# A change to a kernel

A Trainium2 kernel in raw Bass. Each change is traced through the code before it is run; then its result is given, and at the end why.

## The inputs

From the reference program:

~~~python
D_MODEL = 1024
BATCH = 1
SEQ = 256
DEPTH = 2
N_HEADS = 8
HEAD_DIM = 64
QK_WIDTH = 2 * N_HEADS * HEAD_DIM
V_WIDTH = N_HEADS * 2 * HEAD_DIM
Q_BLOCK = 128
ATTN_SCALE = HEAD_DIM ** -0.5
CONV_WIDTH = 31
D_FF = 3584
N_EXPERTS = 8
TOP_K = 2
PLE_DIM = 256
N_EVEN = (DEPTH + 1) // 2
N_ODD = DEPTH // 2
NORM_EPS = 1e-6
LN_EPS = 1e-5
kernel_name = 'hybrid_diffattn_conformer_moe_ple'
~~~

The reference program's inputs, by name, type and shape:

~~~text
x: float32 [1, 256, 1024]
p: float32 [2, 1, 256, 256]
mix_norm_g: float32 [2, 1024]
ffn_norm_g: float32 [2, 1024]
attn_w_qkv: float32 [1, 1024, 3072]
attn_w_o: float32 [1, 1024, 1024]
attn_g_q: float32 [1, 2, 64]
attn_g_k: float32 [1, 2, 64]
attn_lam_q1: float32 [1, 64]
attn_lam_k1: float32 [1, 64]
attn_lam_q2: float32 [1, 64]
attn_lam_k2: float32 [1, 64]
attn_g_sub: float32 [1, 128]
conv_w_pw1: float32 [1, 1024, 2048]
conv_b_pw1: float32 [1, 2048]
conv_w_dw: float32 [1, 31, 1024]
conv_b_dw: float32 [1, 1024]
conv_ln_g: float32 [1, 1024]
conv_ln_b: float32 [1, 1024]
conv_w_pw2: float32 [1, 1024, 1024]
conv_b_pw2: float32 [1, 1024]
ffn_w_gate: float32 [1, 1024, 3584]
ffn_w_up: float32 [1, 1024, 3584]
ffn_w_down: float32 [1, 3584, 1024]
moe_w_router: float32 [1, 1024, 8]
moe_b_router: float32 [1, 8]
moe_w_gate: float32 [1, 8, 1024, 3584]
moe_w_up: float32 [1, 8, 1024, 3584]
moe_w_down: float32 [1, 8, 3584, 1024]
ple_w_proj: float32 [2, 256, 1024]
ple_norm_g: float32 [2, 1024]
ple_gate_norm_g: float32 [2, 1024]
ple_w_gate: float32 [2, 1024, 1024]
~~~

## The kernel

This version passes the check below. Parts that the changes do not touch are left out, as marked.

~~~python
from contextlib import ExitStack
import concourse.bass as bass
from concourse import mybir
F32 = mybir.dt.float32
F32R = mybir.dt.float32r
I32 = mybir.dt.int32
ACT = mybir.ActivationFunctionType
ALU = mybir.AluOpType
AX = mybir.AxisListType.X
P = 128
CW = 512
UNIT = 2 * CW
# ... lines 13 to 15 left out
CG = 32
RING = 14
SPLIT = 4
def program(nc, x, p, mix_norm_g, ffn_norm_g, attn_w_qkv, attn_w_o, attn_g_q, attn_g_k,
# ... lines 20 to 24 left out
    _, S, D = x.shape
    T = S // P
    KT = D // P
    FF = ffn_w_gate.shape[2]
    STEPS = FF // CW
    NE = moe_w_router.shape[2]
# ... lines 31 to 35 left out
    LIGHT = P // 2
    HW = CW // 2
    GW = 2 * CW
    GROUPS = 4
    EXTRA = P // 4
    QW = HW // 2
    NQ = 4
# ... lines 43 to 45 left out
    NENT = 2 * NE
# ... lines 47 to 59 left out
    U_MOE = U_PROJ1 + 2
# ... lines 61 to 65 left out
    with ExitStack() as ctx:
        def sb(name, shape, dt=F32, to=ctx):
            return to.enter_context(nc.sbuf_tensor(name, shape, dt))
        def sem(name):
            return ctx.enter_context(nc.semaphore(name))
# ... lines 71 to 78 left out
        ident = sb("identity", [P, P])
# ... lines 80 to 91 left out
        xel, sgl, hTl, selTl = overlay(
# ... lines 93 to 95 left out
        hrow, = overlay(("h_rows", [P, T, D], F32))
# ... lines 97 to 101 left out
        xehi, xelo, rows_g, rows_x = overlay(("job_act_hi", [P, KT, P], F32R), ("job_act_lo", [P, KT, P], F32R),
# ... lines 103 to 106 left out
        sg, hid, hThi, hTlo, ysb, sel, selg, selT = overlay(
# ... lines 108 to 111 left out
        _, hTf, _, selgl, _, hidl, sell = overlay(
# ... lines 113 to 119 left out
        _, ylo, yhi, _, selT_r = overlay(
            ("before_expert_out_lo", [P, 3 * T * CW], F32), ("expert_out_lo", [P, D], F32R),
            ("expert_out_hi", [P, D], F32R), ("before_one_hot_T_r", [P, 2 * T * P], F32), ("one_hot_T_r", [P, S], F32R))
        xe = sg[:, 1, :].rearrange("p (k n) -> p k n", k=KT)
# ... lines 124 to 143 left out
        ps = ctx.enter_context(nc.psum_tensor("psum", [P, 8, CW], F32))
# ... lines 145 to 245 left out
        rows_ready = sem("gathered_rows_ready")
        rows_done = sem("gathered_rows_done")
        extra_rows_ready = sem("extra_rows_ready")
        extra_rows_done = sem("extra_rows_done")
        xe_ready = sem("gather_ready")
# ... lines 251 to 266 left out
        xe_done = sem("gather_done")
        selg_done = sem("one_hot_gated_done")
        xehi_done = sem("gather_hi_done")
        xelo_done = sem("gather_lo_done")
        selT_ready = sem("one_hot_T_ready")
        selT_done = sem("one_hot_T_done")
        ylo_done = sem("expert_out_lo_done")
        y_done = sem("y_done")
        sc_ready = sem("scatter_ready")
        sc_done = sem("scatter_added")
        scl_ready = sem("extra_scatter_ready")
        scl_done = sem("extra_scatter_added")
        dve_seq = sem("dve_seq")
        act_seq = sem("act_seq")
        tile_done = sem("gate_tile_done")
        emb1_saved = sem("embedding_1_saved")
        emb1_in = sem("embedding_1_in")
# ... lines 284 to 290 left out
        def after(n, per, j):
            return n if j is None else j * per + n
# ... lines 293 to 297 left out
        DOWN = [24, 48, 72, 80]
        UNITS = [8, 8, 8, 4]
# ... lines 300 to 315 left out
            def add(self, ins):
                ins.then_inc(self.s, 1)
                self.n += 1
                return self.n
            def wait(self, n):
                self.eng.wait_ge(self.s, n)
            def step(self, ins):
                self.wait(self.add(ins))
        def raw(u):
            return ring[:, (u // 2) % RING, (u % 2) * UNIT:(u % 2 + 1) * UNIT]
# ... lines 326 to 333 left out
        def _(sp):
            def load(piece, src, j, kt=4):
                slot = piece % RING
                if piece >= RING:
                    sp.wait_ge(lo_done, after(2 * (piece - RING) + 2, JOB, j))
                dst = ring[:, slot, :].rearrange("p (t n) -> p t n", t=kt)
                sp.dma_start(dst, src).then_inc(piece_in[slot], 16)
# ... lines 341 to 344 left out
            def feed_forward(first, wg, wu, wd, j=None, proj=None):
                def rows(at, s):
# ... lines 347 to 377 left out
            def rows(at, wd, s, j):
# ... lines 379 to 392 left out
            def big_half(h, wg, wu, wd):
                first, j = U_MOE // 2, 1 + h
# ... lines 395 to 440 left out
            sp.wait_ge(rows_ready, after(2, 2, last))
# ... lines 442 to 451 left out
        def _(pool):
            pool.memset(ident[:, :], 0.0).then_inc(pool_seq, 1)
# ... lines 454 to 467 left out
            pool.dma_start(rbias[:, :], moe_b_router.broadcast_to([P, NE])).then_inc(late_in, 16)
            def embedding_inputs(i):
                pool.dma_start((pnat, pnat1)[i][:, :, :], p[i, 0].rearrange("(t p) d -> p t d", p=P)).then_inc(p_in, 16)
                if i:
                    pool.wait_ge(alo_done, 24)
                    pool.dma_start(ysb[:, :], ffn_norm_g[1:2, :].broadcast_to([P, D])).then_inc(g_in, 16)
# ... lines 474 to 484 left out
        def _(pe):
# ... lines 486 to 491 left out
            def linear_unit(u, i, banks, tiles, j=None, ah=ahi, al=alo):
                wait_unit(u, j)
                s = u % SPLIT
                for k in range(2):
                    kt = 2 * i + k
                    cols = slice(k * CW, (k + 1) * CW)
                    for t in range(tiles):
                        rows = slice(t * P, (t + 1) * P)
# ... lines 500 to 502 left out
            def linear_tiles(first, banks, j):
                for t in range(T):
                    rows = slice(t * P, (t + 1) * P)
# ... lines 506 to 517 left out
            def transpose_half(src, half, banks=4):
                for b in range(2):
                    bank = banks + 2 * half + b
# ... lines 521 to 595 left out
            pe.transpose(ps[:, 0, 0:NV], stage_v, ident[0:NV, 0:NV]).then_inc(vecsT_ready, 1)
# ... lines 597 to 600 left out
            for c in range(NQKV):
# ... lines 602 to 616 left out
                if c == 0:
# ... lines 618 to 620 left out
                    pe.transpose(ps[:, 6, P:2 * P], stage_t[1], ident[:, :]).then_inc(tapsT_ready, 1)
# ... lines 622 to 676 left out
            def p_part(u, j, k, t, banks):
                wait_unit(u + k, j)
                s = (u + k) % SPLIT
                for half in range(2):
                    rows, cols = slice(t * P, (t + 1) * P), slice(half * CW, (half + 1) * CW)
# ... lines 682 to 721 left out
            for c in range(4):
                pe.wait_ge(chunk_free, C_PW1 + c - 1)
                for i in range(4):
# ... lines 725 to 728 left out
                    for k in range(2):
                        kt = 2 * i + k
                        for b in range(4):
                            cols = slice(k * CW + b * P, k * CW + (b + 1) * P)
                            bank, at = 2 * (c % 2) + b // 2, (b % 2) * S
# ... lines 734 to 750 left out
            for ch in range(KT):
# ... lines 752 to 755 left out
                for k in range(TAPG):
                    for g in range(4):
                        rows = slice(g * CG, (g + 1) * CG)
# ... lines 759 to 771 left out
            for kt in range(KT):
# ... lines 773 to 775 left out
                for t in range(T):
                    rows = slice(t * P, (t + 1) * P)
                    for a in (ahi, alo):
                        last = pe.matmul(ps[:, 0, 2 * t * NE:2 * (t + 1) * NE], a[:, kt, rows], wr2[:, kt, :],
# ... lines 780 to 786 left out
            pe.matmul(ps[:, 1, 0:2 * NE], upper[:, :], m, start=True, stop=False, skip_group_check=True)
            pe.matmul(ps[:, 1, NE:2 * NE], ones[:, :], m[:, 0, :], start=False, stop=True,
                      skip_group_check=True).then_inc(cnt_ready, 1)
            for t in range(T):
                last = pe.matmul(ps[:, 3, 0:NE], ones[:, :], m[:, t, :], start=t == 0, stop=t == T - 1)
            last.then_inc(cnt_ready, 1)
            def gather_rows(slots, bank):
                if slots == LIGHT:
                    for t in range(T):
                        for half in range(2):
# ... lines 797 to 802 stand in the diff
                            last = pe.matmul(ps[:, bank + half, :], sel[:, t, :], hrow[:, t, half * CW:(half + 1) * CW],
                                             start=t == 0, stop=t == T - 1)
                        last.then_inc(rows_ready, 1)
            def gather_transpose(slots, bank, n, j):
                for half in range(1 if slots == LIGHT else 2):
                    pe.wait_ge(rows_done, after(n + (2 if slots == LIGHT else half + 1), 2, j))
                    for k in range(4):
                        last = pe.transpose(ps[:, bank + half, k * P:(k + 1) * P],
                                            rows_g[:, half, k * P:(k + 1) * P], ident[:, :])
                    last.then_inc(xe_ready, 2 if slots == LIGHT else 1)
            p_plain(1, 1).then_inc(lo_done, 2)
# ... lines 814 to 821 stand in the diff
                for t in range(T):
                    last = pe.transpose(ps[:, bank, t * P:(t + 1) * P], selg[:, t, :], ident[:, :])
                last.then_inc(selT_ready, 1)
            def next_rows(j, slots, bank=6):
                pe.wait_ge(selT_done, j + 1)
                pe.wait_ge(sel_done, j + 2)
                gather_rows(slots, bank)
            def full_scatter(half, t):
                tokens, cols = slice(t * P, (t + 1) * P), slice(half * CW, (half + 1) * CW)
                pe.matmul(ps[:, 2 + 2 * half + t, :], selT_r[:, tokens], yhi[:, cols], start=True, stop=False)
                pe.matmul(ps[:, 2 + 2 * half + t, :], selT_r[:, tokens], ylo[:, cols],
                          start=False, stop=True).then_inc(sc_ready, 1)
            def light_scatter(done, banks):
                pe.wait_ge(ylo_done, 2 * done + 2)
                for n in range(4):
                    t, rows = n // 2, slice(n % 2 * LIGHT, (n % 2 + 1) * LIGHT)
                    tokens = slice(t * P, (t + 1) * P)
# ... lines 839 to 848 stand in the diff
                    slot = (u // 2) % RING
                    pe.wait_ge(piece_in[slot],
# ... lines 851 to 872 stand in the diff
                            light_transpose(middle)
                        if s == 0 and unit == GATE[0] and i == 3 and pair is not None:
                            pe.wait_ge(scl_done, 4)
                            for half in range(2):
                                pe.wait_ge(ylo_done, 4 * pair + (half + 5))
                                for t in range(T):
                                    full_scatter(half, t)
# ... lines 880 to 893 stand in the diff
                pe.wait_ge(xe_done, j + 2)
                for s in range(GROUPS):
                    pe.wait_ge(gsilu_done, step(s))
                    if s == 2 and (last_job or between):
                        pe.wait_ge(selT_done, done + 1)
                    light_linear(GATE[s], s, 0, s - 1 if s else None)
                    if s == 0:
                        pe.wait_ge(sc_done, 4 * done + 4)
                    if s in (1, 2):
                        light_down(s - 1)
                    if s == 1:
                        if embedding:
                            pe.wait_ge(e_done, 2)
                        select_transpose(done, 2 if last_job else 6)
                    light_linear(UP[s], s, 1)
                if not (last_job or between):
# ... lines 910 to 912 left out
                if not (last_job or between):
                    gather_transpose(P, 6, 2, j)
                light_down(3)
                if between:
                    light_scatter(done, (1, 2, 3, 6))
                if last_job:
# ... lines 919 to 926 stand in the diff
                def wide_unit(u, hi, lo, banks, first, last):
                    wait_unit(u, j)
                    for half in range(2):
                        cols = slice(half * CW, (half + 1) * CW)
                        ins = three(ps[:, banks + half, :], hi, lo, whi[:, u % SPLIT, cols], wlo[:, u % SPLIT, cols],
                                    first, last)
                    ins.then_inc(unit_used, 1)
                def small_linear(unit, s, banks, middle=None):
                    for i in range(UNITS[s]):
                        if s < 3:
                            wide_unit(U_MOE + unit + i, xehi[:, i, :], xelo[:, i, :], banks, i == 0, i == KT - 1)
                        else:
                            linear_unit(U_MOE + unit + i, i, banks, 1, j, xehi, xelo)
                        if middle is not None and i == (3 if s < 3 else 0):
                            small_transpose(middle)
                        if s == 0 and unit == GATE[0] and i == 3:
                            light_scatter(j - 1, (4, 5, 3, 2))
# ... lines 944 to 949 left out
                def small_down(s):
                    pe.wait_ge(ghTlo_done, step(s + 1))
                    for kt in range(UNITS[s]):
# ... lines 953 to 955 left out
                        rows = slice(kt * P, (kt + 1) * P)
# ... lines 957 to 974 left out
            def big_half(h):
# ... lines 976 to 978 left out
                def wide_unit(unit, hi, lo, banks, first, last):
                    pe.wait_ge(big_lo_done, unit + 1)
                    s = (U_MOE + unit) % SPLIT
                    for half in range(2):
                        cols = slice(half * CW, (half + 1) * CW)
                        ins = three(ps[:, banks + half, :], hi, lo, whi[:, s, cols], wlo[:, s, cols], first, last)
                    ins.then_inc(unit_used, 1)
                def narrow_unit(unit, i, bank):
                    pe.wait_ge(big_lo_done, unit + 1)
# ... lines 988 to 1006 left out
                def extra_down(unit, s, kt):
                    pe.wait_ge(big_lo_done, unit + 1)
                    w = raw(U_MOE + unit)
                    per = UNITS[s] // NQ
# ... lines 1011 to 1045 left out
                def down_section(s):
                    pe.wait_ge(ghTlo_done, GROUPS + seen + s + 1)
                    def main(kt):
                        rows = slice(kt * P, (kt + 1) * P)
                        wide_unit(BDOWN[s] + kt, hThi_row[:, rows], hTlo_row[:, rows], 4,
# ... lines 1051 to 1055 left out
                def in_gate(s):
                    def behind(i):
                        if s == 0 and i == 0:
                            for t in range(T):
                                for q in range(NQ):
                                    ins = pe.matmul(ps[quarters[q], 7, 0:HW], sell[:, t, :],
                                                    hrow[:, t, q * HW:(q + 1) * HW], start=t == 0, stop=t == T - 1)
                            ins.then_inc(extra_rows_ready, 1)
                        if s == 0 and i == 2:
                            pe.wait_ge(extra_rows_done, 1)
                            for k in range(2):
                                ins = pe.transpose(ps[:, 7, k * P:(k + 1) * P], rows_x[:, k * P:(k + 1) * P], ident[:, :])
                            ins.then_inc(xel_ready, 1)
# ... lines 1069 to 1075 stand in the diff
                            pe.wait_ge(sc_done, 12)
                            pe.wait_ge(selg_done, 3)
                            pe.wait_ge(selgl_done, 1)
                            for t in range(T):
                                ins = pe.transpose(ps[:, 2, t * P:(t + 1) * P], selg[:, t, :], ident[:, :])
                            ins.then_inc(selT_ready, 1)
                            for t in range(T):
                                ins = pe.transpose(ps[:, 3, t * P:(t + 1) * P], selgl[:, t, :], ident[:, :])
# ... lines 1084 to 1101 left out
                for s in (one, two):
# ... lines 1103 to 1109 left out
                    linear_section(BUP[s], s, 2, HW, in_up(s))
                pe.wait_ge(sel_done, 3 + h)
                gather_rows(LIGHT, 1)
# ... lines 1113 to 1115 left out
                gather_transpose(LIGHT, 0, 2, 1 + h)
                down_section(two)
            def big_extra_scatter():
                pe.wait_ge(yl_done, 1)
                for half in range(2):
# ... lines 1121 to 1127 stand in the diff
            big_extra_scatter()
            pe.wait_ge(tab_done, 1)
            pairs, last = job_counts(pe)
            with pe.Fori(0, pairs) as i:
                light_job(2 * i + 3, pair=i)
                small_job(2 * i + 4)
            light_job(last, last_job=True, pair=pairs)
# ... lines 1135 to 1138 left out
        def _(act):
            def split_hi(u, j):
# ... lines 1141 to 1144 left out
                act.activation(whi[:, u % SPLIT, :], raw(u), ACT.Copy).then_inc(hi_done, 1)
            split = Splitter(split_hi)
            own = Order(act, act_seq)
            rows = [(V_MIX, mix_norm_g, 16), (V_FFN, ffn_norm_g, 16), (V_PLEG, ple_gate_norm_g, 16),
# ... lines 1149 to 1183 left out
            def qk_transposed(c):
                act.wait_ge(qkT_ready, c + 1)
                dst, gain = (qT, V_GQ) if c < 2 else (kT, V_GK)
# ... lines 1187 to 1191 left out
            for c in range(NQKV):
                q = U_QKV + 4 * c + 3
                pair = ps[:, 2 * (c % 2):2 * (c % 2) + 2, :]
                if c < 4:
# ... lines 1196 to 1199 left out
                    act.activation(xn[:, :, CW:D], pair, ACT.Square).then_inc(qk_sq, 1)
# ... lines 1201 to 1204 left out
                else:
                    split.to(q + 4)
                    act.wait_ge(unit_used, q + 1)
                    act.activation(v_sb[:, :, (c - 4) * CW:(c - 3) * CW], pair, ACT.Copy).then_inc(v_done, 1)
            act.activation(ident_r[:, :], ident[:, :], ACT.Copy)
            act.activation(mask_r[:, :], mask[:, :], ACT.Copy).then_inc(mask_r_done, 1)
            act.wait_ge(late_in, 16 * N_LATE)
            act.activation(wr2[:, :, 0:NE], wr[:, :, :], ACT.Copy).then_inc(wr_done, 1)
# ... lines 1213 to 1226 left out
            def head_out(h):
# ... lines 1228 to 1232 left out
                act.activation(xn[:, :, h * P:(h + 1) * P],
                               ps[:, 6 + h % 2, 0:S].rearrange("p (t n) -> p t n", t=T),
                               ACT.Copy).then_inc(o_done, 1)
            split.to(U_WO + 4)
            exps(0)
            for h in range(H):
# ... lines 1239 to 1243 left out
                act.activation(amixT[:, h % 2, :], ps[:, 4 + h % 2, 0:3 * P], ACT.Copy).then_inc(amT_done, 1)
# ... lines 1245 to 1250 left out
            def feed_forward(u0, n0, j, job):
                u = u0
                def hidden_hi(n):
                    act.wait_ge(hT_ready, after(n, STEPS, job))
                    act.activation(hThi[:, :, :], ps[:, 2:4, :], ACT.Copy).then_inc(hThi_done, 1)
# ... lines 1256 to 1282 left out
            act.activation(pThi[:, :, :], ps[:, 4, :].rearrange("p (k n) -> p k n", k=2),
                           ACT.Copy).then_inc(pThi_done, 1)
# ... lines 1285 to 1334 left out
            act.activation(xn[:, 1, S:2 * S], ps[:, 4, 0:S], ACT.Copy).then_inc(rbc_done, 1)
# ... lines 1336 to 1366 left out
            for b in range(KT):
# ... lines 1368 to 1370 left out
                if b % 2:
                    act.wait_ge(cs_done, b + 1)
                    act.activation(ahi[:, b - 1:b + 1, :], csq[:, b - 1:b + 1, :], ACT.Copy).then_inc(ahi_done, 1)
            split.to(U_PW2 + 6)
            act.wait_ge(pT_ready, 2)
            act.activation(pT1[:, :, :], ps[:, 7, :].rearrange("p (k n) -> p k n", k=2), ACT.Copy).then_inc(pThi_done, 1)
# ... lines 1377 to 1386 left out
            def gather_hi(n, j):
                for b in range(2):
                    act.wait_ge(xe_ready, after(n + b + 1, 2, j))
                    act.activation(xehi[:, 4 * b:4 * b + 4, :],
                                   ps[:, 6 + b, :].rearrange("p (k n) -> p k n", k=4),
                                   ACT.Copy).then_inc(xehi_done, 1)
            def rows_copy(slots, bank, n, j):
                if slots == LIGHT:
                    act.wait_ge(rows_ready, after(n + 2, 2, j))
                    act.activation(rows_g[:, 0, :], ps[:, bank, :], ACT.Copy).then_inc(rows_done, 2)
                else:
                    for half in range(2):
                        act.wait_ge(rows_ready, after(n + half + 1, 2, j))
                        act.activation(rows_g[:, half, :], ps[:, bank + half, :], ACT.Copy).then_inc(rows_done, 1)
            def gather_light(n, j, bank=7, last_alone=False):
                act.wait_ge(xe_ready, after(n + 2, 2, j))
# ... lines 1403 to 1429 stand in the diff
                    if s == 1:
                        act.wait_ge(selT_ready, done + 1)
                        act.activation((selT if last_job else selT_r)[:, :], ps[:, 2 if last_job else 6, 0:S],
                                       ACT.Copy).then_inc(selT_done, 1)
                if not (last_job or between):
                    rows_copy(P, 6, 2, j)
                hidden_T(3)
                if not (last_job or between):
                    gather_hi(2, j)
                if embedding:
                    act.wait_ge(emb1_saved, 16)
                if not last_job:
# ... lines 1442 to 1448 stand in the diff
                def step(n):
                    return after(GROUPS + n, GROUPS, j)
                def small_hi(s):
                    act.wait_ge(ghT_ready, step(s + 1))
                    n = UNITS[s] // 4
                    act.activation(hThi[:, 0:n, :], ps[:, 2:2 + n, :], ACT.Copy).then_inc(ghThi_done, 1)
                split.j, split.next = j, U_MOE + 4
                for s in range(GROUPS):
# ... lines 1457 to 1464 left out
                    if s == 1:
                        split.to(U_MOE + UP[1] + 3)
                        act.wait_ge(selT_ready, j + 1)
                        act.activation(selT_r[:, :], ps[:, 6, 0:S], ACT.Copy).then_inc(selT_done, 1)
# ... lines 1469 to 1475 left out
                for half in range(2):
                    act.activation(yhi[:, half * CW:(half + 1) * CW], ps[:, 4 + half, :],
                                   ACT.Copy).then_inc(y_done, 1)
            def big_half(h):
# ... lines 1480 to 1483 left out
                def small_hi(s):
                    act.wait_ge(ghT_ready, GROUPS + seen + s + 1)
                    n = UNITS[s] // 4
                    act.activation(hThi[:, 0:n, :], ps[:, 2:2 + n, :], ACT.Copy).then_inc(ghThi_done, 1)
                def extra_T(s):
                    act.wait_ge(lhT_ready, s + 1)
                    n = UNITS[s] // NQ
                    act.activation(hTl[:, 0:n, :], ps[:, 6, 0:n * P].rearrange("p (f n) -> p f n", f=n),
                                   ACT.Copy).then_inc(lhT_done, 1)
                for s in (one, two):
                    u, n = U_MOE + BGATE[s], UNITS[s]
                    if s == 0:
                        split.to(u + 5)
                        act.wait_ge(extra_rows_ready, 1)
                        act.activation(rows_x[:, :], ps[:, 7, 0:HW], ACT.Copy).then_inc(extra_rows_done, 1)
                        split.to(u + 7)
                        act.wait_ge(xel_ready, 1)
                        act.activation(xel[:, :, :].rearrange("p (q k) n -> p k q n", q=NQ),
                                       ps[:, 7, 0:KT * EXTRA].rearrange("p (k q n) -> p k q n", k=2, q=NQ),
                                       ACT.Copy).then_inc(xel_done, 1)
                    if s == 2:
                        split.to(u + 8)
                        act.wait_ge(selTl_ready, 1)
                        act.activation(selT_r[:, :], ps[:, 2, 0:S], ACT.Copy).then_inc(selT_done, 1)
                        act.activation(selTl[:, :], ps[:, 3, 0:S], ACT.Copy).then_inc(selTl_done, 1)
# ... lines 1509 to 1527 left out
                rows_copy(LIGHT, 1, 2, 1 + h)
                split.to(U_MOE + BDOWN[two] + 4)
                small_hi(two)
                extra_T(two)
# ... lines 1532 to 1538 stand in the diff
            act.wait_ge(unit_used, U_MOE + 3 * JOB)
            for half in range(2):
                act.activation(yhi[:, half * CW:(half + 1) * CW], ps[:, 4 + half, :],
                               ACT.Copy).then_inc(y_done, 1)
            act.wait_ge(tab_done, 1)
            pairs, last = job_counts(act)
            with act.Fori(0, pairs) as i:
                light_job(2 * i + 3)
                small_job(2 * i + 4)
            split.j = last
            light_job(last, last_job=True)
# ... lines 1550 to 1562 left out
        def _(dve):
            def split_lo(u, j):
                dve.wait_ge(hi_done, after(u + 1, JOB, j))
                dve.tensor_tensor(wlo[:, u % SPLIT, :], raw(u), whi[:, u % SPLIT, :].bitcast(F32),
                                  ALU.subtract).then_inc(lo_done, 1)
# ... lines 1568 to 1619 left out
            for c in range(NQKV):
                q = U_QKV + 4 * c + 3
                pair = ps[:, 2 * (c % 2):2 * (c % 2) + 2, :]
# ... lines 1623 to 1668 left out
            for h in range(H):
# ... lines 1670 to 1677 left out
                parts = (slice(0, P), slice(P, 3 * P))
# ... lines 1679 to 1715 left out
            def feed_forward(u0, n0, j, job):
# ... lines 1717 to 1728 left out
                def hidden_lo(n):
                    dve.wait_ge(hThi_done, after(n, STEPS, job))
                    dve.tensor_tensor(hTlo[:, :, :], ps[:, 2:4, :], hThi[:, :, :].bitcast(F32),
                                      ALU.subtract).then_inc(hTlo_done, 1)
# ... lines 1733 to 1748 left out
            dve.tensor_tensor(pTlo[:, :, :], ps[:, 4, :].rearrange("p (k n) -> p k n", k=2),
                              pThi[:, :, :].bitcast(F32), ALU.subtract).then_inc(pTlo_done, 1)
# ... lines 1751 to 1852 left out
            for b in range(4):
                pair = cy[:, 2 * b:2 * b + 2, :]
# ... lines 1855 to 1861 left out
            for b in range(4):
                dve.wait_ge(ahi_done, 20 + b + 1)
                dve.tensor_tensor(alo[:, 2 * b:2 * b + 2, :], csq[:, 2 * b:2 * b + 2, :],
                                  ahi[:, 2 * b:2 * b + 2, :].bitcast(F32), ALU.subtract).then_inc(alo_done, 1)
# ... lines 1866 to 1914 left out
            dve.tensor_tensor(small[:, 138:140], m12[:, 2:4], m12[:, 0:2], ALU.subtract).then_inc(r_step, 1)
# ... lines 1916 to 1925 left out
            own.step(dve.scalar_tensor_tensor(pos8, ps[:, 1, 0:2 * NE].rearrange("p (t e) -> p t e", t=T), FAR, pick,
                                              ALU.add, ALU.mult))
            own.step(dve.tensor_scalar(jpos[:, :, 0:1], pos8[:, :, 0:1], -FAR, None, ALU.add))
            def one_hot(col):
                for t in range(T):
                    ins = dve.tensor_scalar(sel[:, t, :], iota[:, :], jpos[:, t, col], None, ALU.is_equal)
                ins.then_inc(sel_done, 1)
            def one_hot_slots(col, slots):
                for t in range(T):
                    lanes = iota[:, 0:slots].unsqueeze(1).broadcast_to([P, P // slots, slots])
                    ins = dve.tensor_scalar(selg[:, t, :].rearrange("p (o n) -> p o n", n=slots), lanes,
                                            jpos[:, t, col], None, ALU.is_equal)
                ins.then_inc(selg_done, 1)
            def one_hot_gated(col, slots):
                for t in range(T):
                    lanes = iota[:, 0:slots].unsqueeze(1).broadcast_to([P, P // slots, slots])
                    ins = dve.tensor_scalar(selg[:, t, :].rearrange("p (o n) -> p o n", n=slots), lanes,
                                            jpos[:, t, col], jgate[:, t, col], ALU.is_equal, ALU.mult)
                ins.then_inc(selg_done, 1)
# ... lines 1945 to 1954 stand in the diff
            keymax, entries, over, pairs, need = (few[:, i:i + 1] for i in range(5))
            trow = piece(232, NCOL + 2)
            pos16, gate16 = ([piece(256 + 64 * i + 16 * t, NENT) for t in range(T)] for i in range(2))
            NJ = NCOL - 1
            grid = lambda i: piece(512 + i * 256, NJ * NENT).rearrange("p (c e) -> p c e", e=NENT)
# ... lines 1960 to 1977 stand in the diff
            own.step(dve.tensor_scalar(heavy, size, LIGHT + 0.5, None, ALU.is_gt))
            larger = piece(512, NENT * NENT).rearrange("p (e o) -> p e o", o=NENT)
            n = own.add(dve.tensor_tensor(larger, key16.unsqueeze(1).broadcast_to([P, NENT, NENT]),
                                          key16.unsqueeze(2).broadcast_to([P, NENT, NENT]), ALU.is_gt))
# ... lines 1982 to 1991 left out
            own.step(dve.tensor_scalar(alone, rank, pairs, 2.0, ALU.subtract, ALU.mult))
            own.step(dve.tensor_scalar(alone, alone, 2.0, None, ALU.add))
            own.step(dve.tensor_tensor(alone, alone, column, ALU.subtract))
# ... lines 1995 to 2027 left out
            def gather_lo(seen):
                for b in range(2):
                    dve.wait_ge(xehi_done, seen + (b + 1))
                    dve.tensor_tensor(xelo[:, 4 * b:4 * b + 4, :],
                                      ps[:, 6 + b, :].rearrange("p (k n) -> p k n", k=4),
                                      xehi[:, 4 * b:4 * b + 4, :].bitcast(F32),
                                      ALU.subtract).then_inc(xelo_done, 1)
# ... lines 2035 to 2037 left out
            def next_one_hot(j, col):
                dve.wait_ge(xe_ready, 2 * j + 2)
                one_hot(col)
            def scatter_add(j, banks, col, order=range(4)):
                for k in order:
                    half, t = (k % 2, k // 2) if banks[0] in (1, 4) else (k // 2, k % 2)
                    dve.wait_ge(sc_ready, 4 * j + k + 1)
# ... lines 2045 to 2053 stand in the diff
                    dve.wait_ge(y_done, 2 * done + (half + 1))
# ... lines 2055 to 2068 stand in the diff
                    dve.tensor_tensor(hid_row[:, 0:cols], sg_row[:, 0:cols], ps[:, 1, 0:cols],
                                      ALU.mult).then_inc(gh_done, 1)
                    if s == 2:
                        following()
                if gathered is not None:
                    gather_lo(gathered)
                if not between:
                    dve.wait_ge(lo_done, after(first + JOB, JOB, unit_job))
            def small_job(j):
                def step(n):
                    return after(GROUPS + n, GROUPS, j)
# ... lines 2080 to 2085 left out
                def small_lo(s):
                    n = UNITS[s] // 4
                    dve.wait_ge(ghThi_done, step(s + 1))
                    dve.tensor_tensor(hTlo[:, 0:n, :], ps[:, 2:2 + n, :], hThi[:, 0:n, :].bitcast(F32),
                                      ALU.subtract).then_inc(ghTlo_done, 1)
# ... lines 2091 to 2106 left out
            def split_big(u, j):
                dve.wait_ge(hi_done, U_MOE + JOB * j + u + 1)
                dve.tensor_tensor(wlo[:, (U_MOE + u) % SPLIT, :], raw(U_MOE + u),
                                  whi[:, (U_MOE + u) % SPLIT, :].bitcast(F32), ALU.subtract).then_inc(big_lo_done, 1)
            units = Splitter(split_big)
            def big_half(h):
# ... lines 2113 to 2128 left out
                def hidden_lo(s):
                    n = UNITS[s] // 4
                    dve.wait_ge(ghThi_done, GROUPS + seen + s + 1)
                    dve.tensor_tensor(hTlo[:, 0:n, :], ps[:, 2:2 + n, :], hThi[:, 0:n, :].bitcast(F32),
                                      ALU.subtract).then_inc(ghTlo_done, 1)
# ... lines 2134 to 2150 left out
            def big_extra_scatter():
# ... lines 2152 to 2154 left out
                for q in range(NQ):
                    rows = slice(q * EXTRA, (q + 1) * EXTRA)
                    ins = dve.tensor_copy(hid_row[rows, q * HW:(q + 1) * HW], ps[rows, 7, 0:HW])
# ... lines 2158 to 2163 left out
                    dve.tensor_tensor(cols, cols, ps[:, (2, 3, 6, 7)[k], :], ALU.add).then_inc(scl_done, 1)
            def first_following():
                next_one_hot(0, slice(2, 3))
                own.step(dve.tensor_scalar(extra_pos, jpos[:, :, 2], -float(P), None, ALU.add))
                for t in range(T):
# ... lines 2169 to 2178 stand in the diff
            scatter_add(0, (4, 5, 3, 2), slice(0, 1), range(2, 4))
            big_half(0)
            one_hot_slots(slice(1, 2), LIGHT)
            light_job(2, lambda: None, between=True)
            light_lo(1)
# ... lines 2184 to 2191 left out
            with dve.Fori(0, pairs) as i:
                j = 2 * i + 3
                one_hot_slots(bass.ds(j, 1), LIGHT)
                scatter_add(2 * i + 2, (2, 3, 4, 5), bass.ds(2 * i + 2, 1))
                light_job(j, lambda: next_one_hot(j, bass.ds(j + 1, 1)), 2 * i + 2)
# ... lines 2197 to 2208 left out
            for half in range(2):
                dve.wait_ge(sc_ready, 4 * last + (2 * half + 2))
# ... lines 2211 to 2245 left out
~~~

## The check

Each version is built for the chip and then run in the instruction-level simulator with its race detector on. The run must end, and the outputs must be finite and agree with the reference within bounds. A version can fail by a data race, a semaphore race, a deadlock, NaN or inf, wrong values, a read of memory that it has not written, or a refusal by the build. The simulator fills memory that was never written with NaN and refuses most reads of bytes that still belong to an earlier tile. The race detector takes semaphore waits and drains, with what follows from them, as order. Queue order serves between TensorE's matmuls and transposes, except in the row-tile case below; on another engine it does not order a compute instruction's write after an earlier compute instruction's read, whatever the distance. It also counts as data races, when nothing orders them, two engines on one PSUM bank and 32-partition quadrant, reads included; two matmuls from different row tiles of one tiling mode into one bank and quadrant; and two Pool instructions in which different Q7 cores both read or both write the same 16 partitions, the cores being counted from each operand's start partition. A wait on an engine's compute instruction covers its earlier compute instructions. Most reads of SBUF or PSUM bytes last written under another tensor's name are refused, padding included.

## Change 1, to the kernel above

~~~diff
--- before.py
+++ after.py
@@ -797,6 +797,12 @@
                             last = pe.matmul(ps[half * LIGHT:(half + 1) * LIGHT, bank, :], sel[:, t, 0:LIGHT],
                                              hrow[:, t, half * CW:(half + 1) * CW], start=t == 0, stop=t == T - 1)
                     last.then_inc(rows_ready, 2)
+                elif slots == EXTRA:
+                    for t in range(T):
+                        for q in range(NQ):
+                            last = pe.matmul(ps[q * EXTRA:(q + 1) * EXTRA, bank, 0:HW], sel[:, t, 0:EXTRA],
+                                             hrow[:, t, q * HW:(q + 1) * HW], start=t == 0, stop=t == T - 1)
+                    last.then_inc(rows_ready, 2)
                 else:
                     for half in range(2):
                         for t in range(T):
@@ -814,8 +820,11 @@
             pe.sem_inc(unit_used, 2)
             pe.wait_ge(hf_done, T)
             pe.wait_ge(sel_done, 1)
-            gather_rows(LIGHT, 2)
-            gather_transpose(LIGHT, 2, 0, None)
+            gather_rows(EXTRA, 2)
+            pe.wait_ge(rows_done, 2)
+            for k in range(2):
+                last = pe.transpose(ps[:, 2, k * P:(k + 1) * P], rows_x[:, k * P:(k + 1) * P], ident[:, :])
+            last.then_inc(xe_ready, 2)
             pe.sem_inc(ghT_ready, GROUPS)
             def select_transpose(j, bank=6):
                 pe.wait_ge(selg_done, j + 1)
@@ -839,10 +848,23 @@
                     pe.matmul(ps[:, banks[n], :], selT_r[rows, tokens], yhi[rows, 0:CW], start=True, stop=False)
                     pe.matmul(ps[:, banks[n], :], selT_r[rows, tokens], ylo[rows, 0:CW],
                               start=False, stop=True).then_inc(sc_ready, 1)
-            def light_job(j, last_job=False, pair=None, between=False, embedding=False):
+            def quarter_scatter(done, banks):
+                pe.wait_ge(ylo_done, 2 * done + 2)
+                for t in range(T):
+                    for q in range(NQ):
+                        rows, tokens, cols = slice(q * EXTRA, (q + 1) * EXTRA), slice(t * P, (t + 1) * P), q % 2 * HW
+                        dst = ps[:, banks[2 * t + q // 2], cols:cols + HW]
+                        pe.matmul(dst, selT_r[rows, tokens], yhi[rows, 0:HW], start=True, stop=False)
+                        ins = pe.matmul(dst, selT_r[rows, tokens], ylo[rows, 0:HW], start=False, stop=True)
+                        if q % 2:
+                            ins.then_inc(sc_ready, 1)
+            def light_job(j, last_job=False, pair=None, between=False, embedding=False, slots=LIGHT):
                 first = U_MOE + (HALF if between else 0)
                 unit_job, done = (1, 1) if between else (j, j)
-                halves = [slice(half * LIGHT, (half + 1) * LIGHT) for half in range(2)]
+                tiles = [slice(at, at + slots) for at in range(0, P, slots)]
+                parts = len(tiles)
+                width = UNIT // parts
+                acts = xe if slots == LIGHT else xel
                 def step(n):
                     return GROUPS + BETWEEN + n if between else after(GROUPS + n, GROUPS, j)
                 def wait_raw(u):
@@ -851,22 +873,23 @@
                                after(16 * (u // 2 // RING + 1), 16 * (JOB // 2 // RING), unit_job))
                 def wide_unit(u, lhs, bank, first, last):
                     wait_raw(u)
-                    for half in range(2):
-                        ins = pe.matmul(ps[halves[half], bank, :], lhs, raw(u)[:, half * CW:(half + 1) * CW],
+                    for g, rows in enumerate(tiles):
+                        ins = pe.matmul(ps[rows, bank, 0:width], lhs, raw(u)[:, g * width:(g + 1) * width],
                                         start=first, stop=last)
                     ins.then_inc(lo_done, 1)
                 def narrow_unit(u, i, bank):
                     wait_raw(u)
                     for k in range(2):
-                        for half in range(2):
-                            at = k * CW + half * HW
-                            ins = pe.matmul(ps[halves[half], bank, 0:HW], xe[:, 2 * i + k, :], raw(u)[:, at:at + HW],
+                        for g, rows in enumerate(tiles):
+                            n = CW // parts
+                            at = k * CW + g * n
+                            ins = pe.matmul(ps[rows, bank, 0:n], acts[:, 2 * i + k, :], raw(u)[:, at:at + n],
                                             start=i + k == 0, stop=i == 3 and k == 1)
                     ins.then_inc(lo_done, 1)
                 def light_linear(unit, s, bank, middle=None):
                     for i in range(UNITS[s]):
                         if s < 3:
-                            wide_unit(first + unit + i, xe[:, i, :], bank, i == 0, i == KT - 1)
+                            wide_unit(first + unit + i, acts[:, i, :], bank, i == 0, i == KT - 1)
                         else:
                             narrow_unit(first + unit + i, i, bank)
                         if i == 1 and middle is not None:
@@ -880,14 +903,14 @@
                             pe.sem_inc(unit_used, JOB)
                 def light_transpose(s):
                     pe.wait_ge(gh_done, step(s + 1))
-                    for f in range(UNITS[s] // 2):
+                    for f in range(UNITS[s] // parts):
                         last = pe.transpose(ps[:, 2, f * P:(f + 1) * P], hid_row[:, row_tile(f, s)], ident[:, :])
                     last.then_inc(ghT_ready, 1)
                 def light_down(s):
                     pe.wait_ge(ghThi_done, step(s + 1))
-                    per = UNITS[s] // 2
+                    per = UNITS[s] // parts
                     for kt in range(UNITS[s]):
-                        wide_unit(first + DOWN[s] + kt, hTf[:, kt % per, halves[kt // per]], 3,
+                        wide_unit(first + DOWN[s] + kt, hTf[:, kt % per, tiles[kt // per]], 3,
                                   s == 0 and kt == 0, s == 3 and kt == UNITS[3] - 1)
                 if pair is None:
                     pe.sem_inc(unit_used, JOB)
@@ -919,8 +942,8 @@
                     pe.wait_ge(y_done, 2 * done + 2)
                     for n in range(4):
                         t, half = n % 2, n // 2
-                        pe.matmul(ps[:, n, :], selT[halves[half], t * P:(t + 1) * P],
-                                  ysb[halves[half], 0:CW], start=True, stop=True).then_inc(sc_ready, 1)
+                        pe.matmul(ps[:, n, :], selT[tiles[half], t * P:(t + 1) * P],
+                                  ysb[tiles[half], 0:CW], start=True, stop=True).then_inc(sc_ready, 1)
             def small_job(j):
                 def step(n):
                     return after(GROUPS + n, GROUPS, j)
@@ -1069,7 +1092,7 @@
                         if s == 0 and i == 3:
                             pe.wait_ge(xel_done, 1)
                         if s == 0 and i == 3:
-                            light_scatter(0, (4, 5, 3, 2))
+                            quarter_scatter(0, (4, 5, 3, 2))
                         if s == 0 and i == UNITS[s] - 1:
                             pe.wait_ge(sc_done, 8)
                         if s == 2 and i == 3:
@@ -1121,7 +1144,7 @@
                     for t in range(T):
                         pe.matmul(ps[:, (2, 3, 6, 7)[2 * half + t], :], selTl[:, t * P:(t + 1) * P],
                                   hid_row[:, half * CW:(half + 1) * CW], start=True, stop=True).then_inc(scl_ready, 1)
-            light_job(0, embedding=True)
+            light_job(0, embedding=True, slots=EXTRA)
             big_half(0)
             light_job(2, between=True)
             big_half(1)
@@ -1403,27 +1426,31 @@
                 act.activation(xe.rearrange("p (h k) n -> p k h n", h=2),
                                ps[:, bank, :].rearrange("p (k h n) -> p k h n", k=4, h=2),
                                ACT.Copy).then_inc(xe_done, 1 if last_alone else 2)
-            rows_copy(LIGHT, 2, 0, None)
-            gather_light(0, None, 2)
+            act.wait_ge(rows_ready, 2)
+            act.activation(rows_x[:, :], ps[:, 2, 0:HW], ACT.Copy).then_inc(rows_done, 2)
+            act.wait_ge(xe_ready, 2)
+            act.activation(xel[:, :, :].rearrange("p (q k) n -> p k q n", q=NQ),
+                           ps[:, 2, 0:KT * EXTRA].rearrange("p (k q n) -> p k q n", k=2, q=NQ),
+                           ACT.Copy).then_inc(xe_done, 2)
             act.wait_ge(lo_done, U_PROJ1 + 2)
             embed_root(4, emb1)
             act.sem_inc(gsilu_done, GROUPS)
             act.sem_inc(ghThi_done, GROUPS)
-            def light_job(j, last_job=False, between=False, embedding=False):
+            def light_job(j, last_job=False, between=False, embedding=False, slots=LIGHT):
                 first = U_MOE + (HALF if between else 0)
                 unit_job, done = (1, 1) if between else (j, j)
                 def step(n):
                     return GROUPS + BETWEEN + n if between else after(GROUPS + n, GROUPS, j)
                 def hidden_T(s):
                     act.wait_ge(ghT_ready, step(s + 1))
-                    n = UNITS[s] // 2
+                    n = UNITS[s] * slots // P
                     act.activation(hTf[:, 0:n, :], ps[:, 2, 0:n * P].rearrange("p (f n) -> p f n", f=n),
                                    ACT.Copy).then_inc(ghThi_done, 1)
                 act.sem_inc(hi_done, JOB)
                 for s in range(GROUPS):
                     if s:
                         hidden_T(s - 1)
-                    cols = UNITS[s] * HW // 4
+                    cols = UNITS[s] * slots
                     act.wait_ge(lo_done, after(first + GATE[s] + UNITS[s], JOB, unit_job))
                     act.wait_ge(gh_done, step(s))
                     act.activation(sg_row[:, 0:cols], ps[:, 0, 0:cols], ACT.Silu).then_inc(gsilu_done, 1)
@@ -1442,7 +1469,8 @@
                     split.j, split.next = (2, U_MOE + HALF) if between else (j + 1, U_MOE)
                     split.to(split.next + 2)
                 act.wait_ge(lo_done, after(first + JOB, JOB, unit_job))
-                act.activation((ysb if last_job else yhi)[:, 0:CW], ps[:, 3, :], ACT.Copy).then_inc(y_done, 2)
+                width = UNIT * slots // P
+                act.activation((ysb if last_job else yhi)[:, 0:width], ps[:, 3, 0:width], ACT.Copy).then_inc(y_done, 2)
                 if not last_job:
                     split.to(split.next + 2)
             def small_job(j):
@@ -1532,7 +1560,7 @@
                 gather_light(2, 1 + h, 0, last_alone=h == 1)
                 split.to(U_MOE + BDOWN[two] + UNITS[two])
                 act.wait_ge(big_lo_done, BDOWN[two] + UNITS[two])
-            light_job(0, embedding=True)
+            light_job(0, embedding=True, slots=EXTRA)
             big_half(0)
             light_job(2, between=True)
             big_half(1)
@@ -1945,10 +1973,10 @@
             one_hot(slice(0, 1))
             dve.tensor_copy(jgate[:, :, 0:1], gate8[:, :, 0:1])
             own.step(dve.tensor_scalar(pos8, pos8, -FAR, None, ALU.add))
-            one_hot_slots(slice(0, 1), LIGHT)
+            one_hot_slots(slice(0, 1), EXTRA)
             def piece(at, n):
                 return scratch[:, at:at + n]
-            count, key, top8, cap, first64 = (piece(8 * i, NE) for i in range(5))
+            count, key, top8, cap, first32 = (piece(8 * i, NE) for i in range(5))
             size, key16, rank, exist, column, expert16 = (piece(48 + 16 * i, NENT) for i in range(6))
             off16, heavy, late, alone = (piece(160 + 16 * i, NENT) for i in range(4))
             few = piece(224, 8)
@@ -1960,18 +1988,18 @@
             by_entry = lambda v: v.unsqueeze(1).broadcast_to([P, NJ, NENT])
             iota_e, iota16 = iota[:, 0:NE], iota[:, 0:NENT]
             dve.wait_ge(cnt_ready, 2)
-            dve.tensor_scalar(first64, iota_e, 0.0, float(LIGHT), ALU.is_equal, ALU.mult)
+            dve.tensor_scalar(first32, iota_e, 0.0, float(EXTRA), ALU.is_equal, ALU.mult)
             dve.tensor_copy(expert16[:, 0:NE], iota_e)
             own.step(dve.tensor_copy(expert16[:, NE:NENT], iota_e))
-            own.step(dve.tensor_tensor(count, ps[:, 3, 0:NE], first64, ALU.subtract))
+            own.step(dve.tensor_tensor(count, ps[:, 3, 0:NE], first32, ALU.subtract))
             own.step(dve.scalar_tensor_tensor(key, count, float(NE), iota_e, ALU.mult, ALU.add))
             own.step(dve.reduce_max(keymax, key, AX))
             own.step(dve.tensor_scalar(top8, key, keymax, None, ALU.is_equal))
             own.step(dve.tensor_scalar(cap, top8, float(EXTRA), float(P), ALU.mult, ALU.add))
             dve.scalar_tensor_tensor(size[:, 0:NE], top8, -1000.0, count, ALU.mult, ALU.add)
             n = own.add(dve.tensor_tensor(size[:, NE:NENT], count, cap, ALU.subtract))
-            dve.tensor_copy(off16[:, 0:NE], first64)
-            n = own.add(dve.tensor_tensor(off16[:, NE:NENT], first64, cap, ALU.add))
+            dve.tensor_copy(off16[:, 0:NE], first32)
+            n = own.add(dve.tensor_tensor(off16[:, NE:NENT], first32, cap, ALU.add))
             own.wait(n)
             dve.scalar_tensor_tensor(key16, size, float(NENT), iota16, ALU.mult, ALU.add)
             dve.tensor_scalar(exist, size, 0.5, None, ALU.is_gt)
@@ -2045,9 +2073,10 @@
                     cols = xres[:, t, half * CW:(half + 1) * CW]
                     dve.scalar_tensor_tensor(cols, ps[:, banks[k], :], jgate[:, t, col], cols,
                                              ALU.mult, ALU.add).then_inc(sc_done, 1)
-            def light_lo(done):
+            def light_lo(done, slots=LIGHT):
                 dve.wait_ge(y_done, 2 * done + 2)
-                dve.tensor_tensor(ylo[:, 0:CW], ps[:, 3, :], yhi[:, 0:CW].bitcast(F32),
+                width = UNIT * slots // P
+                dve.tensor_tensor(ylo[:, 0:width], ps[:, 3, 0:width], yhi[:, 0:width].bitcast(F32),
                                   ALU.subtract).then_inc(ylo_done, 2)
             def full_lo(done):
                 for half in range(2):
@@ -2055,14 +2084,14 @@
                     cols = slice(half * CW, (half + 1) * CW)
                     dve.tensor_tensor(ylo[:, cols], ps[:, 4 + half, :], yhi[:, cols].bitcast(F32),
                                       ALU.subtract).then_inc(ylo_done, 1)
-            def light_job(j, following, gathered=None, last_job=False, between=False):
+            def light_job(j, following, gathered=None, last_job=False, between=False, slots=LIGHT):
                 first = U_MOE + (HALF if between else 0)
                 unit_job = 1 if between else j
                 def step(n):
                     return GROUPS + BETWEEN + n if between else after(GROUPS + n, GROUPS, j)
                 dve.sem_inc(ghTlo_done, GROUPS)
                 for s in range(GROUPS):
-                    cols = UNITS[s] * HW // 4
+                    cols = UNITS[s] * slots
                     dve.wait_ge(gsilu_done, step(s + 1))
                     dve.wait_ge(lo_done, after(first + UP[s] + UNITS[s], JOB, unit_job))
                     dve.wait_ge(ghT_ready, step(s))
@@ -2169,10 +2198,10 @@
                     n = own.add(dve.tensor_scalar(sell[:, t, :], iota[:, 0:EXTRA], extra_pos[:, t:t + 1], None,
                                                   ALU.is_equal))
                 own.wait(n)
-            light_job(0, first_following, 0)
+            light_job(0, first_following, 0, slots=EXTRA)
             units.j = 1
             units.to(2)
-            light_lo(0)
+            light_lo(0, EXTRA)
             units.to(7)
             scatter_add(0, (4, 5, 3, 2), slice(0, 1), range(2))
             units.to(8)
~~~

### Trace

1. The hunks, in order.
- 797: `gather_rows` gains an `EXTRA` branch, four column tiles into `ps[q*32:(q+1)*32, bank, 0:HW]`, `rows_ready` +2.
- 814: first gather uses it on bank 2; two transposes read `rows_x`; `xe_ready` +2.
- 839: new `quarter_scatter`, eight matmul pairs from 32-row slices of `selT_r`, `yhi`, `ylo`; `light_job` gains `slots`, `tiles`, `parts`, `width`, `acts`.
- 851: `wide_unit`, `narrow_unit`, `light_linear` loop over `tiles`; `acts` replaces `xe`.
- 880: `light_transpose` and `light_down` divide by `parts`.
- 919: `halves` renamed `tiles`.
- 1069: `quarter_scatter(0, (4, 5, 3, 2))` replaces `light_scatter`.
- 1121: PE job 0 runs with `slots=EXTRA`.
- 1403: ACT copies bank 2 into `rows_x`, then into `xel`; `n` and `cols` follow `slots`.
- 1442: the `yhi` copy has width `UNIT * slots // P`.
- 1532: ACT job 0 with `EXTRA`.
- 1945, 1960: `one_hot_slots` with `EXTRA`; `first64` becomes `first32`.
- 2045, 2055, 2169: DVE `light_lo` and `light_job` follow `slots`.

2. Constants. P=128, T=2, KT=8, CW=512, UNIT=1024, HW=256, LIGHT=64, EXTRA=32, NQ=4, UNITS=[8,8,8,4]. With `slots=LIGHT`: parts=2, width=512=CW, narrow `n`=256=HW. ACT `n` = UNITS*64//128 = UNITS//2, and `cols` = UNITS*64 = UNITS*HW//4. All `LIGHT` jobs emit what they emitted before, including the renamed last scatter. With `slots=EXTRA`: parts=4, width=256, narrow `n`=128, `cols`=256,256,256,128.

3. First gather, PSUM flags. Does a `start` clear another open group's bits? At t=0, q=0..3 write partitions 0-31, 32-63, 64-95, 96-127 of bank 2 with `start=True`; t=1 accumulates. The Trainium skill, "PSUM — Partial Sum Buffer", states that a first matmul clears bits only on the quadrants it writes, so the four groups are independent. All four contract over 128 partitions, one row tile, and differ only in column tile. The same holds for `wide_unit` (four groups, `start=first`) and `narrow_unit` (`start=i + k == 0` once per quadrant at i=0, k=0). This closes.

4. Semaphores of the first gather. PE: `rows_ready` 0→2. ACT waits 2, copies `ps[:, 2, 0:HW]`, `rows_done` 0→2. PE waits `rows_done` 2 before the transposes overwrite `ps[:, 2, 0:256]`; `xe_ready` 0→2. ACT waits 2, copies 8*32=256 columns into `xel`, `xe_done` 0→2. PE's `light_job(0)` waits `xe_done >= j + 2` = 2 before reading `acts`. Totals equal the removed `rows_copy`, `gather_transpose` and `gather_light`, and each removed wait has a counterpart.

5. Layout of `xel`. Partition q*32+n of `rows_x` holds slot n, model columns q*256..q*256+255. Transpose k gives column q*32+n of d-tile 2q+k. The copy maps source `(k q n)` to `xel` index `(q k)` = 2q+k. `acts[:, i, :]` is thus d-tile i with 32 columns, matching 32 output partitions.

6. Overlays. `rows_x` shares the overlay call with `xehi`, `xelo`, `rows_g`; `xel` shares one with `sgl`, `hTl`, `selTl`. Each is written under its own name by ACT before PE reads it (step 4). What else lies on those bytes at that point, and whether its readers have finished, is set in lines left out; it is not decided here. The later ACT rewrite of `xel` in `big_half` follows ACT's wait on `lo_done` at `first + JOB`, which covers job 0's matmuls.

7. Hidden and down stages. Transposes: UNITS//4 = 2,2,2,1 into bank 2; ACT copies `n` = 8*32//128 = 2 and 4*32//128 = 1. In `light_down`, per=2: kt=0 takes `hTf[:, 0, tiles[0]]`, kt=5 takes `hTf[:, 1, tiles[2]]`, kt=7 takes `hTf[:, 1, tiles[3]]`. For s=3, per=1: kt=0..3 take `hTf[:, 0, tiles[kt]]`. The body of `row_tile` is left out. Bank 3 ends with output columns q*256.. on partitions q*32..; ACT writes `yhi[:, 0:256]`, DVE writes `ylo[:, 0:256]` after `y_done >= 2`, `ylo_done` 0→2. The reads in `quarter_scatter` stay inside `0:HW`.

8. Routing. `one_hot_slots(.., EXTRA)` repeats the 32-slot one-hot four times, so `selT_r` rows q*32+n hold slot n. `count` and `off16` both shift by 32, and the remainder of expert 0 goes to the job table. The two uses agree with each other.

9. `quarter_scatter` run by hand, banks (4, 5, 3, 2), `dst = ps[:, banks[2*t + q//2], cols:cols + HW]`:
- t=0, q=0: operands on partitions 0-31, bank 4, columns 0:256.
- t=0, q=1: partitions 32-63, bank 4, columns 256:512; `sc_ready` 1.
- t=0, q=2: partitions 64-95, bank 5, 0:256. q=3: partitions 96-127, bank 5, 256:512; `sc_ready` 2.
- t=1, q=0,1: bank 3; `sc_ready` 3. q=2,3: bank 2; `sc_ready` 4.
The four increments match `dve.wait_ge(sc_ready, 4 * j + k + 1)`, and `banks[0] in (1, 4)` gives half=k%2, t=k//2, the mapping `2*t + q//2`.

10. Flags in that loop. The `start=True` of q=1 clears bank 4's bits after the q=0 pair has finished; only bits are cleared, data stays. Values would be right if the pairs ran apart.

11. Are they kept apart? The Trainium skill, "TensorE: Matmul & The Clock Gate", states that the row of the tile position follows the operands' start partition, and that K=32 matmuls in distinct row groups run concurrently, starting a few nanoseconds apart. So q=0 is row tile 0 and q=1 is row tile 32, both 32 rows by 128 columns, one tiling mode. Each writes all 128 partitions of bank 4, all four quadrants. The PSUM page states that different row tiles may not access one bank at once and that software must synchronise them; disjoint columns do not help. The only wait in the function is `pe.wait_ge(ylo_done, 2 * done + 2)` at the top. The q=0 pair increments nothing, since `if q % 2` fails, and no wait or drain stands before the q=1 `yhi` matmul. The check takes no queue order between matmuls from different row tiles of one tiling mode into one bank and quadrant. The old `light_scatter` gave each row tile its own `banks[n]`; that separation is gone. This is a data race on bank 4, repeated on banks 5, 3 and 2.

12. Remaining places. `big_half` transposes and gathers keep their waits (`extra_rows_ready`, `extra_rows_done`, `xel_ready`). No tensor is added, so no space sum is needed. The row tile at 96 is among the legal positions 0/32/64/96, with `selT_r`, `yhi` and `ylo` starting on the same partition. Whether the builder accepts `float32r` operands in a 32-row tile the Trainium skill does not say.

13. Weighing. Counts, layouts and flags close in steps 2 to 10. The unordered pair of step 11, q=0 and q=1 into bank 4 in `big_half(0)` at s=0, i=3, is present on every schedule and comes before any output is compared. An overlay clash on `rows_x` or `xel` or a refusal by the build could come earlier, but no printed line shows one. The forecast is a data race, a PSUM bank conflict between row tiles in `quarter_scatter`.

Verdict before the run: it fails with a data race (chance of passing: 4 in 100).

### Result

The version failed with a data race.

~~~text
PsumBankConflict: PSUM bank conflict (core 0): PE WRITE(psum) and the earlier PE WRITE(psum) both use PSUM bank 4, partitions 0-31, and nothing orders them: the earlier instruction is PE instruction #3036 and engine PE is only synchronized with PE instructions through #3028. PSUM collision: two Tensor Engine matmuls from different row tiles (stationary operands at SBUF partitions 0 and 32, tiling mode 32x128) write the same PSUM bank quadrant (partitions 0-127 and 0-127) without ordering. The PE array runs different row tiles of one tiling mode concurrently; on trn2 this is NRT error 1004 (PSUM_COLLISION) at 4 or more fp32 columns per matmul and silently wrong sums at 1-2 columns.
Prior Instruction I-4866 :  PE Matmult out=[dt.float32@psum_set+2048:[[4096, 128], [1, 256]]] in=[dt.float32r@expert_out_lo_set:[[1024, 32], [1, 256]], dt.float32r@one_hot_T_r_set:[[256, 32], [1, 128]]] start_tensor_calc=False stop_tensor_calc=True tile_size=(32, 128) tile_position=(0, 0) 
Current Instruction I-4867 :  PE Matmult out=[dt.float32@psum_set+2304:[[4096, 128], [1, 256]]] in=[dt.float32r@expert_out_hi_set+32768:[[1024, 32], [1, 256]], dt.float32r@one_hot_T_r_set+8192:[[256, 32], [1, 128]]] start_tensor_calc=True stop_tensor_calc=False tile_size=(32, 128) tile_position=(32, 0) 
~~~

## Trying a fix

Step 11 found this fault. I-4866 is the `ylo` matmul of t=0, q=0 (row tile 0) and I-4867 the `yhi` matmul of q=1 (row tile 32). Both write bank 4; PE is synchronized only through #3028, short of #3036.

~~~diff
--- before.py
+++ after.py
@@ -851,6 +851,7 @@
             def quarter_scatter(done, banks):
                 pe.wait_ge(ylo_done, 2 * done + 2)
-                for t in range(T):
-                    for q in range(NQ):
+                for n in range(2 * T):
+                    for q in (n // T, n // T + 2):
+                        t = n % T
                         rows, tokens, cols = slice(q * EXTRA, (q + 1) * EXTRA), slice(t * P, (t + 1) * P), q % 2 * HW
                         dst = ps[:, banks[2 * t + q // 2], cols:cols + HW]
@@ -859,4 +860,7 @@
                         if q % 2:
                             ins.then_inc(sc_ready, 1)
+                        elif t == T - 1 and q == 2:
+                            ins.then_inc(extra_rows_ready, 1)
+                            pe.wait_ge(extra_rows_ready, 2)
             def light_job(j, last_job=False, pair=None, between=False, embedding=False, slots=LIGHT):
                 first = U_MOE + (HALF if between else 0)
~~~

The even quarters fill four distinct banks, and one wait covers them before the odd quarters enter the same banks. `sc_ready` still rises for banks 4, 5, 3, 2. The reused `extra_rows_ready` goes from 1 to 2 after `extra_rows_done` has ordered ACT's wait, so no semaphore race is expected. Left-out uses of that semaphore, and routing or values after this point that the first fault hid, remain the risk; passing is more likely. Chance of passing: 80 in 100.

The patched version passed the check.

The run confirms that the patched order ends without a race and with outputs within bounds; it was not run on a chip. The patch cures the fault. Its single wait holds the odd quarters until all four even pairs finish, although a bank needs only its own even pair, so overlap between the two sets is given up. `light_scatter` and the last job's scatter show no further place to mend.

## Why change 1 failed

The deciding rule is in the Trainium skill, "PSUM — Partial Sum Buffer": different row tiles may not write one bank and quadrant at the same time, and software has to order them.

A run on a chip would be harmed: that page reports error 1004 at 4 or more fp32 columns per matmul, and these write 256 (not run on a chip).

The trace in hindsight. Step 11 decided it, from the bank table of step 9; both hold. Step 1 errs in saying that `light_linear` loops over `tiles`: its hunk only puts `acts` in place of `xe`, and the forecast does not rest on that. The trace named no second fault, and the run of the patched version showed none. Steps 6, 7 and 12 left open the overlays under `rows_x` and `xel`, the body of `row_tile`, and `float32r` operands in a 32-row tile. The message shows those operands built with `tile_size=(32, 128)`. The patched version changes only `quarter_scatter` and reuses `extra_rows_ready`, so the overlay and `row_tile` doubts are settled for the check, though not for the chip.

To carry over. When a change lets matmuls whose operands start at different partitions write one PSUM bank (here four slices into two banks for each `t`), tabulate bank against operand start partition for each matmul. Matmuls from two row tiles of one tiling mode that write one bank and quadrant need an order between them, such as a semaphore wait or a drain that covers the earlier one, even on disjoint columns.
